# A change to a kernel

A Trainium2 kernel in raw Bass. Each change is traced through the code before it is run; then its result is given, and at the end why.

## The inputs

From the reference program:

~~~python
D_MODEL = 1024
BATCH = 1
SEQ = 256
DEPTH = 2
N_EVEN = (DEPTH + 1) // 2
N_ODD = DEPTH // 2
A_HEADS = 8
A_HEAD_DIM = 64
A_WIDTH = A_HEADS * A_HEAD_DIM
MOBA_BLOCK = 256
MOBA_TOPK = 3
Q_CHUNK = 64
ROPE_THETA = 10000.0
B_HEADS = 8
B_HEAD_K = 32
B_HEAD_V = 64
B_KEY_WIDTH = B_HEADS * B_HEAD_K
B_VAL_WIDTH = B_HEADS * B_HEAD_V
GLA_GATE_RANK = 16
GLA_GATE_NORM = 16.0
GLA_CHUNK = 64
MIX_WIDTH = A_WIDTH + B_VAL_WIDTH
EVEN_PROJ = 3 * A_WIDTH + 2 * B_KEY_WIDTH + B_VAL_WIDTH + GLA_GATE_RANK + B_VAL_WIDTH
EVEN_SPLITS = (
    A_WIDTH,
    2 * A_WIDTH,
    3 * A_WIDTH,
    3 * A_WIDTH + B_KEY_WIDTH,
    3 * A_WIDTH + 2 * B_KEY_WIDTH,
    3 * A_WIDTH + 2 * B_KEY_WIDTH + B_VAL_WIDTH,
    3 * A_WIDTH + 2 * B_KEY_WIDTH + B_VAL_WIDTH + GLA_GATE_RANK,
)
D_RNN = D_MODEL
RG_BLOCKS = 4
RG_BLOCK_W = D_RNN // RG_BLOCKS
RG_CONV = 4
LRU_C = 8.0
D_FF = 3 * D_MODEL
FFN_CONV = 3
NORM_EPS = 1e-6
NEG_INF = -1e30
_first_inputs = first_inputs
CHUNK = 64
def setup_inputs(seed=0):
    out = dict(first_inputs(seed))
    for name, value in second_inputs(seed + 1).items():
        if name != "x":
            out[name + "_2"] = value
    return out
def setup_inputs(seed=0):
    import zlib
    import numpy as np
    out = dict(_drawn_inputs(seed))
    spreads = {}
    factors = {'ffn_norm_g': 4.688,
     'od_b_a': 200.0,
     'od_b_x': 200.0,
     'ffn1_pre_2': 3.134,
     'ffn1_post_2': 4.589,
     'b_gate_2': 35.186,
     'b_pool_group_2': 8.0,
     'pool_scale_2': 10.591,
     'ffn2_pre_2': 3.468,
     'ffn2_post_2': 5.11,
     'od_conv_b': 49.92,
     'od_w_a': 39.024,
     'od_w_x': 24.424,
     'od_lambda': 35.2,
     'mix_post_2': 2.769,
     'od_w_in': 8.0,
     'od_conv_w': 8.0,
     'od_w_out': 8.0}
    for name, (base, spread) in spreads.items():
        noise = np.random.default_rng([zlib.crc32(name.encode()), seed]).standard_normal(out[name].shape)
        drawn = base * np.exp(spread * noise) if base else spread * noise
        out[name] = __import__('jax').numpy.asarray(drawn.astype(out[name].dtype))
    for name, factor in factors.items():
        out[name] = (out[name] * factor).astype(out[name].dtype)
    return out
~~~

## The kernel

This version passes the check below. Parts that the changes do not touch are left out, as marked.

~~~python
from contextlib import ExitStack
import numpy as np
import concourse.bass as bass
from concourse import mybir
from concourse.alu_op_type import AluOpType as ALU
F32 = mybir.dt.float32
F32R = mybir.dt.float32r
U32 = mybir.dt.uint32
ACT = mybir.ActivationFunctionType
AX_X = mybir.AxisListType.X
P = 128
T = 256
# ... lines 13 to 15 left out
HEADS = 8
# ... lines 17 to 22 left out
LEVELS = 8
# ... lines 24 to 38 left out
FIRST = [("ev_in", 13, 13), ("ev_out", 4, 4), events("up0", FF1), ("down0", 12, 7),
# ... lines 40 to 48 left out
FIRST_CHUNKS = _c
for _name, _nc, _ne in LAYER:
    C0[_name], E0[_name] = _c, _e
# ... lines 52 to 58 stand in the diff
HALF_STAGES = ["down0", "down1", "downA", "downB"]
CHUNKS = FIRST_CHUNKS + LAYERS2 * LAYER_CHUNKS
STREAM = CHUNKS + RING
# ... lines 62 to 75 left out
NPAR2 = _at
SCR = 48
Q_, K_, V_, BQ, BK, BV, BOG, GK = 0, 4, 8, 12, 14, 16, 20, 24
# ... lines 79 to 85 stand in the diff
YA, PIN, GA, GP, PRE2, ACC2, UU, INV = 0, 8, 16, 24, 32, 38, 41, 44
WIN, DIFF = 16, 20
XC, GB, RR, II, TMP = 0, 8, 16, 24, 32
class Signal:
    def __init__(self, sem, per_layer=0, base=0):
        self.sem, self.per_layer, self.base = sem, per_layer, base
# ... lines 92 to 97 left out
        self.sem, self.names, self.at = sem, names, 0
        assert len(set(names)) == len(names)
    def after(self, name, layer=0):
        n = self.names.index(name) + 1
        return self.sem, n + layer * len(self.names)
    def did(self, name):
        assert self.names[self.at % len(self.names)] == name, (self.names[self.at % len(self.names)], name)
        self.at += 1
        return self.sem, 1
class Relay:
    def __init__(self, sem, names):
        self.sem, self.names = sem, names
    def after(self, name, layer=0):
        return self.sem, self.names.index(name) + 1 + layer * len(self.names)
    def one(self):
        return self.sem, 1
class Chunk:
    def __init__(self, phase, n, layer=0):
        self.n, self.buf, self.phase, self.layer = n, n % 3, phase, layer
        self.number = C0[phase] + n + layer * LAYER_CHUNKS
        self.slot = self.number % RING
# ... lines 119 to 125 stand in the diff
    return [Chunk(phase, n, layer) for n in range(done, count)]
WIDE_COUNT, _w = {}, 0
for _layer, _stages in [(0, FIRST)] + [(_l, LAYER) for _l in range(LAYERS2)]:
# ... lines 129 to 133 left out
def program(nc, x_in, stream, par1_in, par2_in, ev_const, mask_const, mats, inv_in, out):
    with ExitStack() as ctx:
        def sb(name, shape, dt=F32):
            return ctx.enter_context(nc.sbuf_tensor(name, shape, dt))
        def sem(name):
            return ctx.enter_context(nc.semaphore(name))
# ... lines 140 to 144 left out
        with nc.sbuf_tensor("h_first", [P, 16, T], F32), nc.sbuf_tensor("h_spare", [P, 32, T], F32) as spare:
            pass
        hs = sb("h_split", [P, FF1, 2, T], F32R)
        scr = sb("scratch", [P, SCR, T])
        apart = sb("squares", [P, 4, T])
        sqb = apart[:, 0:2, :]
# ... lines 151 to 156 left out
        ps = ctx.enter_context(nc.psum_tensor("psum", [P, 8, 512], F32))
        IDENT, ONES, HEADONES = mat[:, 0, :], mat[:, 1, :], mat[:, 2, :]
        eps = small[:, 0:1]
        RINV = ps[:, 6, 0:T]
        STAT = ps[:, 7, 0:2]
        MEAN, MEAN_NEXT = ps[:, 4, 0:T], ps[:, 6, 0:T]
        RMS, UNRMS = apart[:, 2, :], apart[:, 3, :]
        eps_squared = small[:, 2:3]
        final_pre = small[:, 80:88]
        def S(a, n=1):
            return scr[:, a:a + n, :]
        def S1(a):
            return scr[:, a, :]
        def H(a, n=1):
            return spare[:, a:a + n, :]
# ... lines 172 to 175 left out
        pair_taken = sem("psum_pair_taken")
# ... lines 177 to 184 left out
        def round_chunk(act, n):
            if n < CHUNKS:
                act.wait_ge(landed[n % RAWS], n // RAWS * 16 + 16)
                act.activation(w_hi[:, n % RING, :], raw[:, n % RAWS, :], ACT.Copy).then_inc(hi_ready, 1)
# ... lines 189 to 199 left out
        def multiply(pe, c, tiles_, src, k0, nk, first, last, ready=None, blk0=0, signal=None, hooks={}):
# ... lines 201 to 205 left out
                    opens = first and k == 0 and (m == 0 or dst is not tiles_[0] and first == "apart")
# ... lines 207 to 214 left out
        def multiply_wide(pe, c, banks, src, k0, nk, first, last, ready=None, hooks={}):
# ... lines 216 to 232 left out
        def alternating(pe, first, second, src, nk, hi, lo, k0=0):
            both = (first, second)
            for c in both:
                pe.wait_ge(pair_taken, c.event + 1)
# ... lines 237 to 254 left out
        def bank(pair, tiles=2):
            return ps[:, pair, 0:tiles * T].rearrange("p (m t) -> p m t", m=tiles)
        def take_scaled(dve, c, dst, tiles=2):
            dve.wait_ge(chunk_done, c.number + 1)
            if c.wide:
                dve.wait_ge(up_right, WIDE_COUNT[c.number])
                dve.tensor_tensor(dst, ps[:, c.bank:c.bank + 2, 0:T], right_halves(c),
                                  ALU.add).then_inc(pair_taken, 2)
# ... lines 263 to 266 left out
            dve.tensor_tensor(dst, bank(c.bank, tiles), rinv[:, :].unsqueeze(1).to_broadcast([P, tiles, T]),
                              ALU.mult).then_inc(pair_taken, 1)
        def right_halves(c):
            return S({"pool_in": GP, "mixed": PIN}.get(c.phase, ACC) + 2 * (c.n % RING), 2)
        def copy_right(act, c):
            if c.wide:
                act.activation(right_halves(c), ps[:, c.bank:c.bank + 2, T:2 * T], ACT.Copy).then_inc(up_right, 1)
# ... lines 274 to 282 left out
        def sums_pe(pe, squares, opens, closes):
            for n, part in enumerate(squares):
                for h in range(2):
                    ins = pe.matmul(ps[:, 7, h:h + 1], part[:, h * P:(h + 1) * P], ONES[:, 0:1],
# ... lines 287 to 305 left out
        def residual_pool(pool, tr, l, gain=None):
# ... lines 307 to 312 left out
            for g in range(KT // 2):
                pool.tensor_tensor(x[:, 2 * g:2 * g + 2, :], x[:, 2 * g:2 * g + 2, :],
                                   UNRMS.unsqueeze(1).to_broadcast([P, 2, T]), ALU.mult).then_inc(*tr["resid"].one())
        def fold_dve(dve, both, at, signal):
            dve.wait_ge(*at)
            dve.tensor_tensor(both[:, 0, :], both[:, 0, :], both[:, 1, :], ALU.add).then_inc(*signal)
# ... lines 319 to 324 left out
        def rinv_pe(pe, tr, l):
            pe.wait_ge(*tr["stat"].after("inverse", l))
            for h in range(2):
                ins = pe.matmul(RINV[:, h * P:(h + 1) * P], small[:, 4 + h:5 + h].to_broadcast([P, P]), IDENT,
                                start=h == 0, stop=h == 1)
            ins.then_inc(*tr["stat"].one())
# ... lines 331 to 339 left out
        def pre_pe(pe, phases, tr, summed, l, mean=lambda: None, mean_at=0):
            for ph, n in phases:
                done = 0
                if ph == phases[0][0]:
# ... lines 344 to 346 left out
                    pe.wait_ge(pair_taken, c.last + 1)
# ... lines 348 to 351 left out
        def whole_pe(pe, ph, n, l, done=0):
            for c in chunks(ph, n, l, done):
                pe.wait_ge(pair_taken, c.last + 1)
# ... lines 355 to 381 left out
        def post_dve(dve, tr, gain, nxt, ngain, l, next_layer, last, resid):
            dve.wait_ge(*resid)
            dve.wait_ge(*tr["stat"].after("rms", l))
            for at, ks in enumerate(((0,), (1,), (2, 3), (4, 5), (6, 7))):
# ... lines 386 to 389 left out
                for j in ks:
                    dve.scalar_tensor_tensor(out=x[:, j, :], in0=S1(HB + j), scalar=gain[:, j:j + 1],
                                             in1=x[:, j, :], op0=ALU.mult, op1=ALU.add).then_inc(*tr["x"].one())
# ... lines 393 to 406 left out
        def final_act(act, tr, gain):
            for k in range(KT):
                ins = act.activation(S1(HB + k), x[:, k, :], ACT.Square, scale=gain[:, k:k + 1])
# ... lines 410 to 451 left out
        def out_pe(pe, phase, per, src, nk, hi, lo, l, k0=0, tr=None, post=None, done=2):
            if per == 1 and done == 2:
                alternating(pe, Chunk(phase, 0, l), Chunk(phase, 1, l), src, nk, hi, lo, k0)
            for g, cs, pair, event in groups(phase, per, l):
# ... lines 456 to 465 left out
                apart = tr is not None and g == 3
# ... lines 467 to 474 left out
        def tile_by_tile(pe, c, both, src, k0, nk, first, ready, tr, post, l, have=0):
# ... lines 476 to 497 left out
        def awake_pe(pe, src, n, k0=0):
# ... lines 499 to 505 left out
        def out_act(act, phase, per, tr, dst, l, nxt=None, gain=None):
            if nxt is None:
                act.activation(small[:, 6:7], eps, ACT.Sqrt)
            for g, cs, pair, event in groups(phase, per, l):
# ... lines 510 to 523 left out
                if nxt is not None:
                    split_hi(act, nxt, gain, 6)
                    act.wait_ge(*taken(event))
# ... lines 527 to 532 left out
                if dst is None:
                    act.wait_ge(*taken(event))
# ... lines 535 to 539 left out
        def out_dve(dve, phase, per, tr, dst, l, nxt=None, gain=None):
# ... lines 541 to 552 left out
            for g, cs, pair, event in groups(phase, per, l):
# ... lines 554 to 556 left out
                if g < 3 and per > 1:
                    dve.wait_ge(chunk_done, c.number + 1)
                    for m, bank_ in enumerate((pair, (pair + 1) % BANKS)):
                        evict(g, 1, m, bank(bank_, 1)).then_inc(*tr["half"].one())
                    for m, bank_ in enumerate((pair, (pair + 1) % BANKS)):
# ... lines 562 to 564 left out
                        dve.tensor_tensor(to, tile(bank_, 1).unsqueeze(1), to, ALU.add).then_inc(pair_taken, 1)
# ... lines 566 to 572 left out
                if g < 3:
                    dve.wait_ge(chunk_done, c.number + 1)
                    evict(g, 2, 0, bank(pair)).then_inc(pair_taken, 1)
# ... lines 576 to 586 left out
                evict(3, 1, 0, bank(pair, 1)).then_inc(*tr["tile6_taken"].one())
# ... lines 588 to 599 left out
                evict(3, 1, 1, bank(SPLIT, 1)).then_inc(pair_taken, 1)
# ... lines 601 to 617 left out
        def up_act(act, phase, n, tr, func, conv, pre, l, final=None):
            def gate(c, prev):
                s = (c.n - prev) % RING
                act.wait_ge(*(tr["gate"].count(c.n + 1 - prev, l) if conv else scaled(Chunk(phase, c.n - prev, l))))
# ... lines 622 to 628 left out
            def hi_pair(n):
                act.wait_ge(*tr["hidden"].count(n + 2, l))
                act.activation(hs[:, n:n + 2, 0, :], S(HID + n % RING, 2), ACT.Copy).then_inc(tr["hi"].sem, 2)
# ... lines 632 to 673 left out
        def up_dve(dve, phase, n, tr, conv, pre, l, post=None):
# ... lines 675 to 770 left out
        L = range(1, LEVELS + 1)
        J4 = range(4)
        ev_pe = Steps(sem("ev_pe"), ["z", "lv0a", "lv0b", "rot0"] +
                      sum(([f"rot{i}", f"lv{i}a", f"lv{i}b"] for i in (1, 2, 3)), []) +
                      ["score0", "lv4a", "lv4b", "score1", "lv5a", "lv5b", "bvT", "lv6a", "lv6b", "score2",
                       "score3", "lv7a", "lv7b", "lv8a", "lv8b",
# ... lines 777 to 779 left out
        ev_act = Steps(sem("ev_act"), ["abs", "ex", "ln"] + sum((decays[i] for i in range(1, 6)), []) +
# ... lines 781 to 784 left out
        soft = {j: [f"smask{j}", f"mx{j}_0", f"mx{j}_1", f"nmx{j}"] for j in J4}
        norm = {j: [f"rs{j}", f"pn{j}_0", f"pn{j}_1"] for j in J4}
# ... lines 787 to 793 stand in the diff
                       sum((beside[n] + level_names(n - 3) for n in range(4, 12)), []) +
# ... lines 795 to 802 stand in the diff
        od_act = Steps(sem("od_act"), ["a_0", "b_0", "a_1", "b_1", "hi0", "hi1", "a_2", "b_2", "hi2", "a_3", "b_3"] +
                       sum(ax_names[:2], []) + ["hi3"] + sum(ax_names[2:], []) +
                       sum(([f"a{h}", f"tanh{h}", f"a2{h}"] for h in G4), []) + [f"sqrt{h}" for h in G4] +
                       ["gelu0", "gelu1", "yhi0", "yhi1", "gelu2", "gelu3", "yhi2", "yhi3"])
        od_dve = Steps(sem("od_dve"), conv_names(0) + conv_names(1) + ["lo0", "lo1"] + conv_names(2) + ["lo2"] +
                       conv_names(3) + ["lo3"] + sum(([f"la{2 * h}", f"la{2 * h + 1}", f"ux{h}"] for h in G4), []) +
# ... lines 809 to 822 left out
        cv = {k: Signal(sem(f"cv_{k}"), 8) for k in ("u", "tap2", "tap1", "tap0", "z", "hi", "lo")}
        gate_sig = Signal(sem("gate_sigmoid"), 16)
# ... lines 825 to 839 stand in the diff
            pe.wait_ge(*taken(E0["ev_in"] + EV_Q + j))
            if j < 2:
                pe.wait_ge(*ev_dve.after("sel0b"))
# ... lines 843 to 849 stand in the diff
            pe.wait_ge(*ev_dve.after(f"smask{j - 1}" if j else "rope3"))
# ... lines 851 to 858 stand in the diff
            for m in range(2):
                ins = pe.matmul(ps[:, EV_GK, m * T:(m + 1) * T], scr[0:16, WGK, m * P:(m + 1) * P],
                                scr[0:16, GK, :], start=True, stop=True)
            ins.then_inc(*ev_pe.did("z"))
        def diagonal_pe(pe):
            pe.wait_ge(*ev_dve.after("qs"))
            for half_, b0 in (("a", 0), ("b", 4)):
                for h in range(b0, b0 + 4):
                    o, t = 32 * (h % 4), h // 4
                    for b in range(2):
                        ins = pe.matmul(level0(h, b), scr[o:o + 32, BK + t, b * P:(b + 1) * P],
# ... lines 870 to 887 stand in the diff
                gates_pe(pe)
                diagonal_pe(pe)
            if 4 <= n < 8:
                rotated_pe(pe, n - 4)
            if n in (8, 9, 11):
                scores_pe(pe, n - 8)
# ... lines 894 to 900 stand in the diff
                pe.wait_ge(*ev_act.after("bvt"))
                scores_pe(pe, 2)
        def transposed(pe, src, name, bank0):
            for th in range(2):
                for j in range(4):
                    ins_ = pe.transpose(ps[:, bank0 + th, j * P:(j + 1) * P],
                                        scr[:, src + j, th * P:(th + 1) * P], IDENT)
            ins_.then_inc(*ev_pe.did(name))
        def attention_pe(pe):
            prob = S(PROB, 12).rearrange("p a t -> p (a t)").rearrange("p (h c) -> p h c", h=HEADS)
            def probs_transposed(heads, name, shift=0):
                for h in heads:
                    for b in range(3):
# ... lines 914 to 919 stand in the diff
            pe.wait_ge(*ev_act.after("sel8b"))
            values_pe(pe, H(DECAY, 12), apart[:, :, :], "gpv", 4)
            pe.wait_ge(*ev_act.after("pt"))
# ... lines 923 to 926 left out
            pe.wait_ge(*ev_act.after("gsq"))
            pe.wait_ge(*ev_dve.after("go"))
            probs_transposed((6, 7), "pTc")
            for j in range(4):
                for b in range(2):
                    c = (2 * j + b) * 2
                    ins = pe.matmul(ps[:, 4, c:c + 2], H(EBUF + j)[:, 0, b * P:(b + 1) * P],
                                    HEADONES[:, 0:P:64], start=True, stop=True)
            ins.then_inc(*ev_pe.did("gst"))
            pe.wait_ge(*ev_act.after("vt"))
# ... lines 937 to 939 left out
            spread = H(MBUF, 4).rearrange("p a t -> p (a t)")
            for j in range(4):
                for b in range(2):
                    c = (2 * j + b) * P
                    ins = pe.matmul(ps[:, 4 + j // 2, (j % 2) * T + b * P:(j % 2) * T + (b + 1) * P],
                                    spread[:, c:c + P], IDENT, start=True, stop=True)
            ins.then_inc(*ev_pe.did("gspread"))
            pe.wait_ge(*ev_act.after("ohi"))
# ... lines 948 to 951 left out
            pe.wait_ge(pair_taken, c.event + 1)
            pe.wait_ge(lo_ready, c.number + 1)
            attended_tile_pe(pe, c, 0, tile(c.bank, 0))
            pe.wait_ge(*ev_dve.after("gn3"))
            attended_tile_pe(pe, c, 1, tile(SPLIT, 0))
        def attended_pe(pe, g, k0, nk):
            c = Chunk("ev_out", g)
            pe.wait_ge(pair_taken, c.event + 1)
# ... lines 960 to 967 left out
        def gated_pe(pe):
            for g in range(3):
                c = Chunk("ev_out", g)
                multiply(pe, c, pair_tiles(c.bank), hs, 4, 4, False, True, lambda k: ev_dve.after("glo"),
                         blk0=8, signal=(chunk_done, 1))
        def values_pe(pe, weights_t, values_t, name, bank0=0):
            wt = weights_t.rearrange("p a t -> p (a t)").rearrange("p (h c) -> p h c", h=HEADS)
            vt = values_t.rearrange("p (a b) t -> p a (b t)", a=2)
            for h in range(HEADS):
# ... lines 977 to 979 left out
                ins = pe.matmul(ps[o:o + 64, bank0 + h // 2, P:T], v1, wt[:, h, T:T + P], start=False, stop=True)
            ins.then_inc(*ev_pe.did(name))
        def exps_act(act, j):
            prob = S(PROB, 12).rearrange("p a t -> p (a t)").rearrange("p (h c) -> p h c", h=HEADS)
            act.wait_ge(*ev_dve.after(f"nmx{j}"))
            for n, name in enumerate(exps[j]):
                i, h = n // 2, 2 * j + n % 2
                lo_, hi_ = P * i, P + 2 * P * i
                act.activation(prob[:, h, lo_:hi_], prob[:, h, lo_:hi_], ACT.Exp, scale=0.125,
                               bias=small[:, 16 + 8 * i + h:17 + 8 * i + h],
                               accum_out=small[:, 32 + 8 * i + h:33 + 8 * i + h]).then_inc(*ev_act.did(name))
        def beside_act(act, n):
            if n == 3:
                act.wait_ge(*ev_dve.after("z1"))
                act.activation(sqb[:, :, :], S(GK, 2), ACT.Abs).then_inc(*ev_act.did("abs"))
                act.wait_ge(*ev_act.after("abs"))
                act.activation(sqb[:, :, :], sqb[:, :, :], ACT.Exp, scale=-1.0).then_inc(*ev_act.did("ex"))
                act.wait_ge(*ev_act.after("ex"))
                act.activation(sqb[:, :, :], sqb[:, :, :], ACT.Ln, bias=small[:, 1:2]).then_inc(*ev_act.did("ln"))
# ... lines 999 to 1003 left out
                exps_act(act, n - 8)
            if 4 <= n < 11:
# ... lines 1006 to 1025 stand in the diff
            n = 2 ** (i - 1)
            F = S(GK, 2).rearrange("p a (b s n) -> p (a b) s n", s=2, n=n)
            E = H(EBUF + 2 * (i % 2), 2).rearrange("p a (b s n) -> p (a b) s n", s=2, n=n)
            act.wait_ge(*ev_dve.after(f"al{i}"))
            act.activation(E[:, :, 1, :], F[:, :, 1, :], ACT.Exp).then_inc(*ev_act.did(f"er{i}"))
            act.activation(E[:, :, 0, :], E[:, :, 0, :], ACT.Exp).then_inc(*ev_act.did(f"el{i}"))
        def attention_act(act):
            vt = S(VT, 4).rearrange("p (a b) t -> p a (b t)", a=2)
            decay = H(DECAY, 12).rearrange("p a t -> p (a t)").rearrange("p (h c) -> p h c", h=HEADS)
            act.wait_ge(*ev_dve.after("l_abs"))
# ... lines 1036 to 1045 stand in the diff
            act.wait_ge(*ev_pe.after("gpv"))
            act.activation(H(EBUF, 4), ps[:, 4:8, 0:T], ACT.Square).then_inc(*ev_act.did("gsq"))
            act.wait_ge(*ev_pe.after("vT"))
            act.activation(vt, ps[:, 0:2, :], ACT.Copy).then_inc(*ev_act.did("vt"))
            act.activation(small[:, 6:7], eps, ACT.Sqrt)
            act.wait_ge(*ev_pe.after("gst"))
            act.activation(small[:, 32:48], ps[:, 4, 0:16], ACT.Sqrt, bias=eps).then_inc(*ev_act.did("grms"))
            c = Chunk("ev_in", 12)
            act.wait_ge(chunk_done, c.number + 1)
            refill_hi(act, c)
            act.wait_ge(*ev_pe.after("pv"))
            act.activation(hs[:, 0:4, 0, :], ps[:, 0:4, 0:T], ACT.Copy).then_inc(*ev_act.did("ohi"))
            act.wait_ge(*ev_dve.after("gm"))
            act.activation(hs[:, 4:8, 0, :], S(OB, 4), ACT.Copy).then_inc(*ev_act.did("ghi"))
        def odd_act(act):
# ... lines 1061 to 1064 left out
            def last_tap(g):
                act.wait_ge(*taken(xr[g].event))
                for t, nm in enumerate("ab"):
                    k = 2 * g + t
                    act.activation(S1(XC + k), S1(TMP + 2 * xr[g].slot + t), ACT.Identity,
                                   scale=par1[:, PAR1["odw"] + 4 * k + 3:PAR1["odw"] + 4 * k + 4],
                                   bias=par1[:, PAR1["odb"] + k:PAR1["odb"] + k + 1]).then_inc(*A.did(f"{nm}_{g}"))
            def xr_high(g):
                act.wait_ge(*od_dve.after(f"b3_{g}"))
                act.activation(hs[:, 8 + 2 * g:10 + 2 * g, 0, :], S(XC + 2 * g, 2), ACT.Copy)\
                   .then_inc(*A.did(f"hi{g}"))
            def sigmoids(j):
# ... lines 1077 to 1081 left out
                for t, (dst, b, nm) in enumerate(((RR, "ba", "r"), (II, "bx", "i"))):
                    act.activation(S1(dst + j), tile(AXBANKS[j % 4], t), ACT.Sigmoid,
                                   bias=par1[:, PAR1[b] + j:PAR1[b] + j + 1]).then_inc(*A.did(f"{nm}{j}"))
            def gelu(c, g):
                act.wait_ge(*taken(c.event))
# ... lines 1087 to 1147 left out
        def hybrid_act(act, l):
# ... lines 1149 to 1165 left out
            def hi(n):
                act.wait_ge(*cv["z"].count(n + 1, l))
                act.activation(hs[:, n:n + 1, 0, :], S(ACC2 + n % 3), ACT.Copy).then_inc(*cv["hi"].one())
# ... lines 1169 to 1179 left out
            for at, (kind, n) in enumerate(MIXED):
# ... lines 1181 to 1199 left out
            for g in G4:
# ... lines 1201 to 1205 left out
                act.activation(hs[:, 16 + 2 * g:18 + 2 * g, 0, :], S(PRE2 + 2 * pair, 2), ACT.Copy)\
                   .then_inc(*PL["hi"].one())
            for g in G4:
# ... lines 1209 to 1212 left out
                act.activation(hs[:, 2 * g:2 * g + 2, 0, :], S(YA + 2 * g, 2), ACT.Copy)\
                   .then_inc(*PO["hi"].one())
        def rope_dve(dve, j):
            qk, rot = S(Q_ + 2 * j, 2), S(ROT, 2)
# ... lines 1217 to 1223 stand in the diff
            dve.wait_ge(*ev_dve.after(f"rcos{j}"))
            dve.tensor_tensor(qk, qk, rot, ALU.add).then_inc(*ev_dve.did(f"rope{j}"))
        def maxima_dve(dve, j):
            prob = S(PROB, 12).rearrange("p a t -> p (a t)").rearrange("p (h c) -> p h c", h=HEADS)
# ... lines 1228 to 1234 stand in the diff
            dve.reduce_max(small[:, 24 + 2 * j:26 + 2 * j], two[:, :, P:3 * P], AX_X)\
               .then_inc(*ev_dve.did(f"mx{j}_1"))
# ... lines 1237 to 1239 left out
        def normalise_dve(dve, j):
            prob = S(PROB, 12).rearrange("p a t -> p (a t)").rearrange("p (h c) -> p h c", h=HEADS)
            sums = small[:, 32:48].rearrange("p (i h) -> p i h", i=2)[:, :, 2 * j:2 * j + 2]
            dve.wait_ge(*ev_act.after(exps[j][-1]))
            dve.reciprocal(sums, sums).then_inc(*ev_dve.did(f"rs{j}"))
            dve.wait_ge(*ev_dve.after(f"rs{j}"))
            for i, (a, b) in enumerate(((0, P), (P, 3 * P))):
                two = prob[:, 2 * j:2 * j + 2, a:b]
                dve.tensor_tensor(two, two, small[:, 32 + 8 * i + 2 * j:34 + 8 * i + 2 * j].unsqueeze(2)
                                  .to_broadcast([P, 2, b - a]), ALU.mult).then_inc(*ev_dve.did(f"pn{j}_{i}"))
        lv = S(LVMASK, 4).bitcast(U32).rearrange("p a t -> p (a t)").rearrange("p (i c) -> p i c", c=P)
        def halves(ap, n):
            return ap.rearrange("p a (b s n) -> p (a b) s n", s=2, n=n)
# ... lines 1253 to 1259 stand in the diff
            if i:
                n = 2 ** (i - 1)
                mask = lv[:, i, :].rearrange("p (m s n) -> p m s n", s=2, n=n)[:, :, 1, :]
                for b in range(2):
                    dst = decay[:, b0:b0 + 4, 2 * b * P:(2 * b + 1) * P]\
# ... lines 1265 to 1271 stand in the diff
                    dst, lv[:, i, :].unsqueeze(1).unsqueeze(1).to_broadcast([P, 4, 2, P]),
                    ps[:, 4:8, t * T:(t + 1) * T].rearrange("p h (b t) -> p h b t", t=P))
            ins.then_inc(*V.did(f"sel{i}{half_}"))
        def boundary(dve, i):
            V = ev_dve
            n = 2 ** (i - 1)
# ... lines 1278 to 1295 stand in the diff
            F, E = halves(S(GK, 2), n), halves(H(EBUF + 2 * (i % 2), 2), n)
            M, K = halves(H(MBUF + 2 * (i % 2), 2), n), halves(S(BK, 2), n)
            if i > 2:
                dve.wait_ge(*ev_pe.after(f"lv{i - 2}b"))
            dve.wait_ge(*ev_act.after(f"el{i}"))
            dve.tensor_tensor(M[:, :, 0, :], E[:, :, 0, :], K[:, :, 0, :], ALU.mult).then_inc(*V.did(f"ml{i}"))
            dve.tensor_tensor(F[:, :, 1, :], F[:, :, 1, :], F[:, :, 0, n - 1:n].to_broadcast([P, T // n, n]),
                              ALU.add).then_inc(*V.did(f"f{i}"))
# ... lines 1304 to 1313 stand in the diff
            if n == 1:
                lam = par1[:, PAR1["lam"]:PAR1["lam"] + 8]
                dve.scalar_tensor_tensor(out=small[:, 48:56], in0=lam, scalar=-1.0, in1=lam, op0=ALU.mult, op1=ALU.max)\
                   .then_inc(*V.did("l_abs"))
                dve.wait_ge(*taken(E0["ev_in"]))
                dve.tensor_scalar(S(BQ, 2), S(BQ, 2), 32 ** -0.5, None, ALU.mult).then_inc(*V.did("qs"))
            if n == 3:
                dve.wait_ge(*ev_pe.after("z"))
                for m in range(2):
                    dve.tensor_scalar(S1(GK + m), ps[:, EV_GK, m * T:(m + 1) * T],
                                      par1[:, PAR1["bgk"] + m:PAR1["bgk"] + m + 1], None, ALU.add)\
                       .then_inc(*V.did(f"z{m}"))
                dve.wait_ge(decay_zero, 2)
                dve.wait_ge(*ev_pe.after("lv0b"))
                select_half(dve, 0, "a", 0)
                select_half(dve, 0, "b", 4)
            if n == 4:
                dve.wait_ge(*ev_act.after("abs"))
                dve.tensor_scalar(S(GK, 2), S(GK, 2), 0.0, 1.0 / 16, ALU.min, ALU.mult).then_inc(*V.did("mn"))
                dve.wait_ge(*V.after("mn"))
                dve.wait_ge(*ev_act.after("ln"))
                dve.scalar_tensor_tensor(out=S(GK, 2), in0=sqb[:, :, :], scalar=-1.0 / 16, in1=S(GK, 2),
                                         op0=ALU.mult, op1=ALU.add).then_inc(*V.did("g"))
# ... lines 1337 to 1345 left out
        def attention_dve(dve):
            V = ev_dve
            dve.wait_ge(*ev_act.after("gsq"))
            dve.tensor_copy(S(OB, 4), ps[:, 4:8, 0:T]).then_inc(*V.did("go"))
            pt = S(PT, 12).rearrange("p a t -> p (a t)").rearrange("p (h c) -> p h c", h=HEADS)
            for n, (name, h, b0) in enumerate((("pTb", 4, 2), ("pTc", 6, 6))):
                dve.wait_ge(*ev_pe.after(name))
                dve.tensor_copy(pt[:, h:h + 2, :], ps[:, b0:b0 + 2, 0:3 * P]).then_inc(*V.did(f"pt{n}"))
            dve.wait_ge(*ev_act.after("grms"))
            dve.reciprocal(small[:, 32:48], small[:, 32:48]).then_inc(*V.did("gri"))
            dve.wait_ge(*V.after("gri"))
            dve.tensor_copy(H(MBUF, 4).rearrange("p a t -> p (a t)").rearrange("p (c n) -> p c n", n=64),
                            small[:, 32:48].unsqueeze(2).to_broadcast([P, 16, 64])).then_inc(*V.did("gexp"))
            dve.wait_ge(*ev_act.after("ohi"))
            dve.tensor_tensor(hs[:, 0:4, 1, :], ps[:, 0:4, 0:T], hs[:, 0:4, 0, :].bitcast(F32), ALU.subtract)\
               .then_inc(*V.did("olo"))
            dve.wait_ge(*ev_pe.after("gspread"))
# ... lines 1363 to 1370 left out
            dve.wait_ge(*ev_act.after("ghi"))
# ... lines 1372 to 1375 left out
            def step(name, ins):
                ins.then_inc(*V.did(name))
                dve.wait_ge(*V.after(name))
            dve.wait_ge(*ev_act.after("lam_ex"))
# ... lines 1380 to 1390 left out
        def odd_dve(dve):
# ... lines 1392 to 1397 left out
            def conv(g):
                dve.wait_ge(*od_act.after(f"b_{g}"))
                for d in (1, 2, 3):
                    for t, nm in enumerate("ab"):
# ... lines 1402 to 1405 left out
                        dve.scalar_tensor_tensor(out=scr[:, XC + k, d:T], in0=scr[:, TMP + 2 * xr[g].slot + t, 0:T - d],
                                                 scalar=par1[:, w:w + 1], in1=scr[:, XC + k, d:T],
                                                 op0=ALU.mult, op1=ALU.add).then_inc(*V.did(f"{nm}{d}_{g}"))
# ... lines 1409 to 1434 left out
            def decay(h):
# ... lines 1436 to 1446 left out
            for h in G4:
                dve.wait_ge(*od_act.after(f"a2{h}"))
                dve.scalar_tensor_tensor(out=S(RR + 2 * h, 2), in0=S(XC + 2 * h, 2), scalar=1.0,
                                         in1=S(RR + 2 * h, 2), op0=ALU.add, op1=ALU.mult).then_inc(*V.did(f"v{h}"))
# ... lines 1451 to 1487 left out
        def hybrid_dve(dve, l):
# ... lines 1489 to 1507 left out
            for g in G4:
# ... lines 1509 to 1512 left out
                src = S(PIN + 2 * g, 2)
                for s in range(g + 1):
                    d = 2 ** s
                    dst = S(WIN + 2 * (s % 2), 2)
                    dve.tensor_copy(dst[:, :, 0:d], src[:, :, 0:d]).then_inc(*pool_dve.did(f"w{g}_{s}"))
# ... lines 1518 to 1520 left out
                    src = dst
# ... lines 1522 to 1563 left out
            for g in G4:
# ... lines 1565 to 1568 left out
                dve.tensor_tensor(S(YA + 2 * g, 2), bank(c.bank), S(GA + 2 * g, 2), ALU.mult)\
                   .then_inc(pair_taken, 1)
                refill_lo(dve, c)
            c = Chunk("pool", 0, l)
            for g in G4:
# ... lines 1574 to 1578 left out
                for t in range(2):
                    k = 2 * g + t
                    ins = dve.tensor_scalar(S1(PRE2 + 2 * pair + t), tile((E0["pool"] + g + l * LAYER_EVENTS) % BANKS, t),
                                            par2all[:, l, PAR2["bp"] + k:PAR2["bp"] + k + 1],
                                            par2all[:, l, PAR2["ps"] + k:PAR2["ps"] + k + 1], ALU.add, ALU.mult)
                ins.then_inc(pair_taken, 1)
# ... lines 1585 to 1590 left out
            for g in G4:
# ... lines 1592 to 1594 left out
                dve.tensor_tensor(pre, bank(c.bank), S(GP + 2 * g, 2), ALU.mult).then_inc(pair_taken, 1)
                dve.wait_ge(*taken(c.event))
                dve.tensor_tensor(S(YA + 2 * g, 2), S(YA + 2 * g, 2), pre, ALU.add).then_inc(*PO["m"].one())
# ... lines 1598 to 1627 left out
                sp.dma_start(out[:, 2 * g:2 * g + 2, :], x[:, 2 * g:2 * g + 2, :]).then_inc(out_landed, 16)
            sp.wait_ge(out_landed, 16 * 4)
        @block.gpsimd
# ... lines 1631 to 1643 stand in the diff
            residual_pool(pool, PN["final"], 0, gains("final"))
            for l in range(LAYERS2):
                residual_pool(pool, PN["postA"], l)
                residual_pool(pool, PN["postM"], l)
                if l + 1 < LAYERS2:
                    residual_pool(pool, PN["postB"], l)
        @block.tensor
        def _(pe):
# ... lines 1652 to 1658 stand in the diff
                         signal=(chunk_done, 1),
                         hooks={3: lambda: mean_pe(pe, N["mixnorm0"], start_dve.after("fold"), 0)} if n == 1 else {})
# ... lines 1661 to 1689 left out
            for l in range(LAYERS2):
# ... lines 1691 to 1701 left out
                for g in G4:
                    event = E0["pool"] + g + l * LAYER_EVENTS
                    pe.wait_ge(pair_taken, event + 1)
# ... lines 1705 to 1833 left out
def pack_stream(i):
    s = np.zeros((STREAM, P, BLOCKS * P), np.float32)
    at = [0]
# ... lines 1837 to 1843 left out
    two = [(2 * g, 2 * g + 1) for g in range(4)]
# ... lines 1845 to 1908 left out
def constants(wgk2):
    half_ = 32
# ... lines 1911 to 1921 left out
    mb = masks[:, 0:2].reshape(P, 2 * T)
    mb[:, 0:P] = mb[:, 2 * P:3 * P] = np.where(k <= q, 0.0, -1e30)
    masks[:, 0:2] = mb.reshape(P, 2, T)
    lv = np.zeros((P, LEVELS, P), np.uint32)
# ... lines 1926 to 1956 left out
~~~

## The check

Each version is built for the chip and then run in the instruction-level simulator with its race detector on. The run must end, and the outputs must be finite and agree with the reference within bounds. A version can fail by a data race, a semaphore race, a deadlock, NaN or inf, wrong values, a read of memory that it has not written, or a refusal by the build. The simulator fills memory that was never written with NaN and refuses most reads of bytes that still belong to an earlier tile. The race detector takes semaphore waits and drains, with what follows from them, as order. Queue order serves between TensorE's matmuls and transposes, except in the row-tile case below; on another engine it does not order a compute instruction's write after an earlier compute instruction's read, whatever the distance. It also counts as data races, when nothing orders them, two engines on one PSUM bank and 32-partition quadrant, reads included; two matmuls from different row tiles of one tiling mode into one bank and quadrant; and two Pool instructions in which different Q7 cores both read or both write the same 16 partitions, the cores being counted from each operand's start partition. A wait on an engine's compute instruction covers its earlier compute instructions. Most reads of SBUF or PSUM bytes last written under another tensor's name are refused, padding included.

## Change 1, to the kernel above

~~~diff
--- before.py
+++ after.py
@@ -52,7 +52,7 @@
     _c, _e = _c + _nc, _e + _ne
 LAYER_CHUNKS = _c - FIRST_CHUNKS
 LAYER_EVENTS = sum(n for _, _, n in LAYER)
-BANKS = 4
+BANKS, EVBANKS = 4, 2
 SPLIT, AXBANKS = 5, (4, 5, 6, 7)
 OUT_STAGES = ["ev_out", "down0", "od_out", "down1", "downA", "w_o", "downB"]
 POST_STAGES = OUT_STAGES[4:]
@@ -79,7 +79,7 @@
 WGK, COS, SIN, PERM, ROT = 25, 26, 27, 28, 30
 PROB, VT, MBMASK, LVMASK = 26, 38, 42, 44
 PT, OB = 0, 12
-MBUF, EBUF, QD, DECAY, APART = 0, 4, 8, 12, 24
+MBUF, EBUF, QD, DECAY = 0, 4, 8, 12
 EV_TILES = (BQ, BK, GK, Q_, Q_ + 2, K_, K_ + 2, BV, BV + 2, BOG, BOG + 2, V_, V_ + 2)
 EV_GK, EV_Q = 2, 3
 PRE, ACC, GEL, HID, HB = 0, 8, 16, 20, 24
@@ -119,7 +119,7 @@
         wide = WIDE.get(phase, ())
         self.wide = n in wide
         self.event = E0[phase] + n + layer * LAYER_EVENTS + sum(w < n for w in wide)
-        self.bank = self.event % BANKS
+        self.bank = self.event % (EVBANKS if phase == "ev_in" else BANKS)
         assert not self.wide or self.bank % 2 == 0, phase
         self.last = self.event + 1 if self.wide else self.event
 def chunks(phase, count, layer=0, done=0):
@@ -787,7 +787,7 @@
         ropes = {j: [f"rsin{j}", f"rcos{j}", f"rope{j}"] for j in J4}
         def level_names(i):
             return ([f"ml{i}", f"f{i}"] + ([f"al{i + 1}"] if i < LEVELS else []) +
-                    sum(([f"mr{i}{h}"] + ([f"sel{i - 1}{h}"] if 1 < i < 7 else []) for h in "ab"), []))
+                    [f"mr{i}"] + ([f"sel{i - 1}{h}" for h in "ab"] if 1 < i < 7 else []))
         beside = {4: ropes[0], 5: ropes[1], 6: ropes[2], 7: ropes[3], 8: soft[0], 9: soft[1] + norm[0],
                   10: soft[2] + norm[1], 11: soft[3] + norm[2]}
         ev_dve = Steps(sem("ev_dve"), ["l_abs", "qs", "z0", "z1", "sel0a", "sel0b", "mn", "g", "al1"] +
@@ -795,8 +795,6 @@
                        norm[3] + ["go", "pt0", "pt1", "gri", "gexp", "olo"] +
                        [f"gn{j}" for j in J4] + ["gm", "glo"] + LAMN)
         decay_zero = sem("decay_weights_zeroed")
-        apart_zero = sem("queries_apart_zeroed")
-        apart_ready = sem("queries_apart_copied")
         def conv_names(g):
             return [f"{t}{d}_{g}" for d in (1, 2, 3) for t in "ab"]
         ax_names = [[f"r{j}", f"i{j}"] for j in range(8)]
@@ -825,15 +823,13 @@
         pool_step = Signal(sem("pool_step_done"), 3)
         PL = {k: Signal(sem(f"pool_{k}"), 4) for k in ("hi", "lo")}
         PO = {k: Signal(sem(f"pool_out_{k}"), 4) for k in ("m", "hi", "lo")}
-        def qd(t):
-            return H(QD, 4).rearrange("p (t a) x -> p t (a x)", t=2)[:, t, :]
+        def queries(i):
+            return H(QD + i % 2)[:, 0, :]
         def level0(h, b):
             at = h // 4 * T + b * P
             return ps[:, 4 + h % 4, at:at + P]
-        def level(t, b):
-            return ps[:, 4 + t, b * T:(b + 1) * T]
-        def heads_apart(t):
-            return H(APART + 4 * t, 4)
+        def level(t, b, n=P // 2):
+            return ps[:, 4:8, (2 * t + b) * n:(2 * t + b + 1) * n]
         def selected(i, half_):
             return (ev_act if i > 5 else ev_dve).after(f"sel{i}{half_}")
         def rotated_pe(pe, j):
@@ -843,7 +839,7 @@
             if j > 1:
                 pe.wait_ge(*ev_dve.after(f"rsin{j - 2}"))
             for t in range(2):
-                ins = pe.matmul(ps[:, 6 + j % 2, t * T:(t + 1) * T], scr[:, PERM, 0:P], S1(Q_ + 2 * j + t),
+                ins = pe.matmul(ps[:, 2 + j % 2, t * T:(t + 1) * T], scr[:, PERM, 0:P], S1(Q_ + 2 * j + t),
                                 start=True, stop=True)
             ins.then_inc(*ev_pe.did(f"rot{j}"))
         def scores_pe(pe, j):
@@ -851,8 +847,8 @@
             for h in (2 * j, 2 * j + 1):
                 o = 64 * (h % 2)
                 q, k = scr[o:o + 64, Q_ + j, :], scr[o:o + 64, K_ + j, :]
-                pe.matmul(ps[:, 6 + h % 2, 0:P], q[:, 0:P], k[:, 0:P], start=True, stop=True)
-                ins = pe.matmul(ps[:, 6 + h % 2, P:3 * P], q[:, P:T], k, start=True, stop=True)
+                pe.matmul(ps[:, 2 + h % 2, 0:P], q[:, 0:P], k[:, 0:P], start=True, stop=True)
+                ins = pe.matmul(ps[:, 2 + h % 2, P:3 * P], q[:, P:T], k, start=True, stop=True)
             ins.then_inc(*ev_pe.did(f"score{j}"))
         def gates_pe(pe):
             pe.wait_ge(*taken(E0["ev_in"] + EV_GK))
@@ -870,18 +866,17 @@
                                         scr[o:o + 32, BQ + t, b * P:(b + 1) * P], start=True, stop=True)
                 ins.then_inc(*ev_pe.did(f"lv0{half_}"))
         def level_pe(pe, i):
+            pe.wait_ge(*ev_dve.after(f"mr{i}"))
+            pe.wait_ge(*selected(i - 1, "b"))
+            blocks, n = (1, P) if i == LEVELS else (2, P // 2)
             for t, half_ in enumerate("ab"):
-                pe.wait_ge(*ev_dve.after(f"mr{i}{half_}"))
-                pe.wait_ge(*selected(i - 1, half_))
-                q = qd(t)
-                k = spare[:, MBUF + 2 * (i % 2) + t, :]
-                if i == LEVELS:
-                    ins = pe.matmul(ps[:, 4 + t, :], k[:, 0:P], q, start=True, stop=True)
-                else:
-                    q = q.rearrange("p (h b x) -> p h b x", h=4, b=2)
-                    for b in range(2):
-                        ins = pe.matmul(level(t, b).rearrange("p (h x) -> p h x", h=4),
-                                        k[:, b * P:(b + 1) * P], q[:, :, b, :], start=True, stop=True)
+                for b in range(blocks):
+                    for h in range(4):
+                        o = 32 * h
+                        k = spare[o:o + 32, MBUF + 2 * (i % 2) + t, b * P:(b + 1) * P]
+                        q = queries(i)[o:o + 32, t * P + b * n:t * P + (b + 1) * n]
+                        at = (blocks * t + b) * n
+                        ins = pe.matmul(ps[:, 4 + h, at:at + n], k, q, start=True, stop=True)
                 ins.then_inc(*ev_pe.did(f"lv{i}{half_}"))
         def beside_pe(pe, n):
             if n == 3:
@@ -894,7 +889,7 @@
             if n == 10:
                 pe.wait_ge(*ev_dve.after("smask1"))
                 pe.wait_ge(*taken(E0["ev_in"] + 8))
-                transposed(pe, BV, "bvT", 6)
+                transposed(pe, BV, "bvT", 2)
             if n >= 5:
                 level_pe(pe, n - 4)
             if n == 10:
@@ -914,6 +909,7 @@
                         ins_ = pe.transpose(ps[:, h - shift, b * P:(b + 1) * P], prob[:, h, b * P:(b + 1) * P], IDENT)
                 ins_.then_inc(*ev_pe.did(name))
             pe.wait_ge(*ev_dve.after("pn1_1"))
+            pe.wait_ge(*ev_dve.after("smask3"))
             pe.wait_ge(*taken(E0["ev_in"] + 12))
             probs_transposed(range(0, 4), "pTa")
             pe.wait_ge(*ev_dve.after("smask3"))
@@ -1006,20 +1002,20 @@
                 decays_act(act, n - 2)
             if n == 9:
                 act.wait_ge(*ev_pe.after("bvT"))
-                act.activation(apart[:, :, :].rearrange("p (a b) t -> p a (b t)", a=2), ps[:, 6:8, :], ACT.Copy)\
+                act.activation(apart[:, :, :].rearrange("p (a b) t -> p a (b t)", a=2), ps[:, 2:4, :], ACT.Copy)\
                    .then_inc(*ev_act.did("bvt"))
         def select_act(act, i):
             n = 2 ** (i - 1)
             decay = H(DECAY, 12).rearrange("p a t -> p (a t)").rearrange("p (h c) -> p h c", h=HEADS)
             act.wait_ge(*ev_dve.after("sel5b"))
             for t, half_ in enumerate("ab"):
-                act.wait_ge(*ev_pe.after(f"lv{i}{half_}"))
+                act.wait_ge(*ev_pe.after(f"lv{i}b"))
                 if i > 6:
                     act.wait_ge(*ev_act.after(f"sel{i - 1}{half_}"))
                 for b in range(2):
                     for m in range(P // 2 // n):
                         s0, t0 = 2 * n * m, 2 * b * P + 2 * n * m + n
-                        src = level(t, b)[s0:s0 + n, :].rearrange("p (h m x) -> p h m x", h=4, x=n)[:, :, m, :]
+                        src = level(t, b)[s0:s0 + n, :, m * n:(m + 1) * n]
                         ins = act.activation(decay[s0:s0 + n, 4 * t:4 * t + 4, t0:t0 + n], src, ACT.Copy)
                 ins.then_inc(*ev_act.did(f"sel{i}{half_}"))
         def decays_act(act, i):
@@ -1036,10 +1032,9 @@
             act.activation(small[:, 56:64], small[:, 48:56], ACT.Exp, scale=-1.0).then_inc(*ev_act.did("lam_ex"))
             act.activation(S(BOG, 4), S(BOG, 4), ACT.Silu).then_inc(*ev_act.did("silu"))
             for t, half_ in enumerate("ab"):
-                act.wait_ge(*ev_pe.after(f"lv8{half_}"))
+                act.wait_ge(*ev_pe.after("lv8b"))
                 act.wait_ge(*ev_act.after(f"sel7{half_}"))
-                act.activation(decay[:, 4 * t:4 * t + 4, P:2 * P], ps[:, 4 + t, :].rearrange("p (h t) -> p h t", h=4),
-                               ACT.Copy).then_inc(*ev_act.did(f"sel8{half_}"))
+                act.activation(decay[:, 4 * t:4 * t + 4, P:2 * P], ps[:, 4:8, t * P:(t + 1) * P], ACT.Copy).then_inc(*ev_act.did(f"sel8{half_}"))
             pt = S(PT, 12).rearrange("p a t -> p (a t)").rearrange("p (h c) -> p h c", h=HEADS)
             act.wait_ge(*ev_pe.after("pTa"))
             act.activation(pt[:, 0:4, :], ps[:, 0:4, 0:3 * P], ACT.Copy).then_inc(*ev_act.did("pt"))
@@ -1217,7 +1212,7 @@
             dve.wait_ge(*ev_pe.after(f"rot{j}"))
             if j:
                 dve.wait_ge(*ev_dve.after(f"rope{j - 1}"))
-            dve.tensor_tensor(rot, ps[:, 6 + j % 2, :].rearrange("p (b t) -> p b t", b=2),
+            dve.tensor_tensor(rot, ps[:, 2 + j % 2, :].rearrange("p (b t) -> p b t", b=2),
                               S(SIN).to_broadcast([P, 2, T]), ALU.mult).then_inc(*ev_dve.did(f"rsin{j}"))
             dve.tensor_tensor(qk, qk, S(COS).to_broadcast([P, 2, T]), ALU.mult)\
                .then_inc(*ev_dve.did(f"rcos{j}"))
@@ -1228,7 +1223,7 @@
             two = prob[:, 2 * j:2 * j + 2, :]
             mb = S(MBMASK, 2).rearrange("p a t -> p (a t)")[:, 0:3 * P]
             dve.wait_ge(*ev_pe.after(f"score{j}"))
-            dve.tensor_tensor(two, ps[:, 6:8, 0:3 * P], mb.unsqueeze(1).to_broadcast([P, 2, 3 * P]), ALU.add)\
+            dve.tensor_tensor(two, ps[:, 2:4, 0:3 * P], mb.unsqueeze(1).to_broadcast([P, 2, 3 * P]), ALU.add)\
                .then_inc(*ev_dve.did(f"smask{j}"))
             dve.wait_ge(*ev_dve.after(f"smask{j}"))
             dve.reduce_max(small[:, 16 + 2 * j:18 + 2 * j], two[:, :, 0:P], AX_X).then_inc(*ev_dve.did(f"mx{j}_0"))
@@ -1253,7 +1248,7 @@
         def select_half(dve, i, half_, b0):
             V = ev_dve
             decay = H(DECAY, 12).rearrange("p a t -> p (a t)").rearrange("p (h c) -> p h c", h=HEADS)
-            dve.wait_ge(*ev_pe.after(f"lv{i}{half_}"))
+            dve.wait_ge(*ev_pe.after(f"lv{i}b"))
             if i:
                 dve.wait_ge(*V.after(f"sel{i - 1}{half_}"))
             t = b0 // 4
@@ -1265,7 +1260,7 @@
                         .rearrange("p h (m s n) -> p h m s n", s=2, n=n)[:, :, :, 1, :]
                     ins = dve.copy_predicated(
                         dst, mask.unsqueeze(1).to_broadcast([P, 4, P // 2 // n, n]),
-                        level(t, b).rearrange("p (h m n) -> p h m n", h=4, n=n))
+                        level(t, b).rearrange("p h (m n) -> p h m n", n=n))
             else:
                 dst = decay[:, b0:b0 + 4, :].rearrange("p h (b t) -> p h b t", t=P)[:, :, 0:3:2, :]
                 ins = dve.copy_predicated(
@@ -1278,18 +1273,14 @@
             F, E = halves(S(GK, 2), n), halves(H(EBUF + 2 * (i % 2), 2), n)
             dve.wait_ge(*(V.after(f"f{i - 1}") if i > 1 else V.after("g")))
             if i > 2:
-                dve.wait_ge(*V.after(f"mr{i - 2}b"))
+                dve.wait_ge(*V.after(f"mr{i - 2}"))
             dve.tensor_tensor(E[:, :, 0, :], F[:, :, 0, n - 1:n].to_broadcast([P, T // n, n]), F[:, :, 0, :],
                               ALU.subtract).then_inc(*V.did(f"al{i}"))
-        def right(dve, i, t, half_):
+        def right(dve, i):
             n = 2 ** (i - 1)
-            E = H(EBUF + 2 * (i % 2) + t).rearrange("p a (m s n) -> p (a m) s n", s=2, n=n)
-            dve.wait_ge(*ev_pe.after(f"lv{i - 1}{half_}"))
-            dve.tensor_tensor(
-                qd(t).rearrange("p (h m n) -> p h m n", h=4, n=n),
-                E[:, :, 1, :].unsqueeze(1).to_broadcast([P, 4, P // n, n]),
-                heads_apart(t).rearrange("p h (m s n) -> p h m s n", s=2, n=n)[:, :, :, 1, :], ALU.mult)\
-               .then_inc(*ev_dve.did(f"mr{i}{half_}"))
+            E, Q = halves(H(EBUF + 2 * (i % 2), 2), n), halves(S(BQ, 2), n)
+            dve.tensor_tensor(queries(i).rearrange("p (m n) -> p m n", n=n), E[:, :, 1, :], Q[:, :, 1, :],
+                              ALU.mult).then_inc(*ev_dve.did(f"mr{i}"))
         def level_dve(dve, i):
             V = ev_dve
             n = 2 ** (i - 1)
@@ -1304,10 +1295,10 @@
             if i < LEVELS:
                 boundary(dve, i + 1)
             if i == 1:
-                dve.wait_ge(apart_ready, 8)
-            for t, half_ in enumerate("ab"):
-                right(dve, i, t, half_)
-                if 1 < i < 7:
+                dve.wait_ge(*V.after("qs"))
+            right(dve, i)
+            if 1 < i < 7:
+                for t, half_ in enumerate("ab"):
                     select_half(dve, i - 1, half_, 4 * t)
         def beside_dve(dve, n):
             V = ev_dve
@@ -1631,13 +1622,6 @@
         def _(pool):
             pool.memset(H(MBUF, 4), 0.0).then_inc(decay_zero, 1)
             pool.memset(H(DECAY, 12), 0.0).then_inc(decay_zero, 1)
-            pool.memset(H(APART, 8), 0.0).then_inc(apart_zero, 1)
-            pool.wait_ge(*ev_dve.after("qs"))
-            pool.wait_ge(apart_zero, 1)
-            for t in range(2):
-                for h in range(4):
-                    pool.tensor_copy(heads_apart(t)[32 * h:32 * h + 32, h, :], scr[32 * h:32 * h + 32, BQ + t, :])\
-                        .then_inc(apart_ready, 1)
             pool.wait_ge(*ev_dve.after("glo"))
             pool.dma_start(S(INV, 4), inv_in).then_inc(inv_landed, 16)
             pool.wait_ge(inv_landed, 16)
@@ -1652,7 +1636,7 @@
             pe.sem_inc(pair_taken, BANKS)
             for n in range(13):
                 c = Chunk("ev_in", n)
-                pe.wait_ge(pair_taken, c.event + 1)
+                pe.wait_ge(pair_taken, c.event + 1 + BANKS - EVBANKS)
                 pe.wait_ge(lo_ready, c.number + 1)
                 multiply(pe, c, [tile(c.bank, 0)] if n == EV_GK else pair_tiles(c.bank), xs, 0, KT, True, True,
                          (lambda k: N["mixnorm0"]["lo"].count(k + 1)) if n == 0 else None,
~~~

### Trace

1. Hunks in order.
 - Constants: `EVBANKS = 2`; `APART` dropped.
 - `Chunk.bank`: `ev_in` uses `event % 2`, so PSUM banks 0 and 1.
 - `level_names`: one `mr{i}` in place of two, then both `sel`.
 - Two Pool semaphores removed.
 - `queries(i)` at `H(QD + i % 2)` replaces `qd`; `level(t, b)` becomes 64 columns of each of banks 4 to 7; `heads_apart` removed.
 - Rotation, scores and `bvT`: banks 6, 7 become 2, 3, in writers and readers.
 - `level_pe`: 32-row matmuls, head h into bank 4+h.
 - `pTa` gains a wait on `smask3`.
 - ACT and DVE selects wait for `lv{i}b` and read the new layout.
 - `boundary` and `right`: one `mr`, and the wait on the previous level leaves `right`.
 - `level_dve` waits `qs` at level 1.
 - Pool: `APART` memset and copies removed.
 - PE: `pair_taken` wait becomes `c.event + 1 + BANKS - EVBANKS`.

2. Can an `ev_in` chunk overwrite an unevicted pair? `pe.sem_inc(pair_taken, BANKS)` starts the count at 4. Event 0 waits 3, event 1 waits 4, event 2 waits 5 (event 0 evicted), event 7 waits 10 (events 0 to 5), event 12 waits 15 (events 0 to 10). Bank n%2 was last used by event n-2, and that eviction is covered on every trip. `take_scaled` reads `c.bank`, so it follows.

3. The next phase: `ev_out` starts at event 13, bank 13 % 4 = 1, waiting for 14, which means only events 0 to 9. Event 11 also sat in bank 1. Is it out? `attention_pe` has `pe.wait_ge(*taken(E0["ev_in"] + 12))` before `pTa`, and all the later output matmuls follow on PE. That covers all thirteen.

4. Banks 2 and 3, in use order. `z` is written to `ps[:, EV_GK]`, bank 2, where no chunk now lies. DVE reads it at `z0`, `z1`; `rot0` (bank 2) waits `sel0b`, which stands after `z1`. `rot1` goes to bank 3; `rot2` waits `rsin0`, `rot3` waits `rsin1`. `score0` waits `rope3`, past all `rsin`. `score1` waits `smask0`; `bvT` waits `smask1`; `score2` follows the PE wait on ACT's `bvt`; `score3` waits `smask2`. `pTa` writes banks 0 to 3 and now waits `smask3`, the last read of 2 and 3. Each write follows the other engine's last read, so the bank × quadrant collision of the Trainium skill's PSUM page is not met. Scores keep row 0 in bank 2 and row 64 in bank 3 on every trip, so no bank mixes those row tiles.

5. Banks 4 to 7. `level_pe` puts head h, rows 32h, into bank 4+h; `level0` does the same with `32 * (h % 4)` and `4 + h % 4`. Thus each bank sees one 32-row tile. Level i waits `selected(i - 1, "b")`: level 1 `sel0b`, level 6 `sel5b` on DVE, level 7 `sel6b` on ACT, level 8 `sel7b`. Both halves share the four banks; could half a be read while half b is written? Every reader waits `lv{i}b`. ACT's first select waits `sel5b`, so DVE and ACT do not meet there. `gpv` waits `sel8b`. Nothing open.

6. Shapes. Level 1 (n=1): E right half [P, 256, 1], BQ the same, `queries` [P, 256]. PE takes 64 columns at `t * P + b * 64`, output at (2t+b)·64, ending at 256; `level` names those columns. Level 5 (n=16): the select views [P, 4, 4, 16] on destination, mask and source. Level 7 (n=64) on ACT: m=0, partitions 0 to 63, columns 0 to 63. Level 8: blocks=1, 128 columns at t·128, read as `ps[:, 4:8, t * P:(t + 1) * P]`. Query feature rows 32h pair with key rows 32h, as in `level0`. Dropping the zero-padded copies keeps the same sum over 32 rows.

7. `queries` reuse: `right(i)` overwrites what `level_pe(i-2)` read, and its own wait is gone. `level_dve` keeps `dve.wait_ge(*ev_pe.after(f"lv{i - 2}b"))` for i>2, ahead of `right`. For level 3 that is `lv1b`; levels 1 and 2 have fresh slots. Closed for 8 too, by `lv6b`.

8. E and BQ. `right(i)` reads `er{i}`'s output; the wait on `el{i}` covers the earlier `er{i}`. ACT rewrites that slot at `er{i+2}` after `al{i+2}`, which waits `mr{i}`. BQ is scaled at `qs`; level 1 waits it, and the Trainium skill's VectorE page says a same-engine read after write is not safe unaided. BQ is later overwritten by `go` (scratch 12 to 15): `go` waits `gsq`, from `gpv`, from `sel8b`, from `lv8b`, from `mr8`. Ordered.

9. Signal order for `Steps.did`: `level_names(2)` gives `ml2, f2, al3, mr2, sel1a, sel1b`; the code issues ml, f, `boundary(3)`, `right`, then selects a and b. Level 1 ends at `mr1`; level 8 has no `al`. They match.

10. Removed Pool block: Pool still memsets MBUF and DECAY, and DVE waits `decay_zero` 2. `queries` is written whole before PE reads it. No printed reader of H(24) to H(31) remains in this phase.

11. Does the shallower ring deadlock? PE's chunk n needs eviction n-2. DVE's side work for n needs PE's side work for n, and PE's needs `mr{n-4}` from DVE's n-1. Trip 5: `lv1` needs `mr1` (DVE 4), and chunk 5 needs eviction 3. Trip 10: `lv6` needs `mr6` and `sel5b` (DVE 9), the latter needing `lv5b` (PE 9). Trip 12: eviction 10 needs DVE 9, which asks for `score1` and `el6`. No cycle in these. The earliest eviction needs the inverse norm, for which `mean_pe` makes the mean on PE; it must be issued before chunk 2's wait. `mean_pe` is hooked into chunk 1, but some lines of this loop are left out, so this remains a risk and not a finding.

12. Weighing: no race, wrong index or unwritten read was found. The riskiest new access is `right` writing `queries(i)` without its old wait, closed by the `lv{i - 2}b` wait in `level_dve`. The one open point is a possible hang at chunk 2 on unprinted lines. The forecast is a pass.

Verdict before the run: it passes the check (chance of passing: 77 in 100).

### Result

The version passed the check. It also gave the right result on a Trainium2 chip.

## Why change 1 passed

A near version failed with a data race:

~~~text
PsumBankConflict: PSUM bank conflict (core 0): DVE READ(psum) and the earlier PE WRITE(psum) both use PSUM bank 4, partitions 0-31, and nothing orders them: the earlier instruction is PE instruction #300 and engine DVE is only synchronized with PE instructions through #295.
Prior Instruction I-485 :  PE Matmult out=[dt.float32@psum_set+2240:[[4096, 128], [1, 64]]] in=[dt.float32@h_spare_set+2496:[[8192, 32], [1, 64]], dt.float32@h_spare_set+896:[[8192, 32], [1, 128]]] start_tensor_calc=True stop_tensor_calc=True tile_size=(32, 128) tile_position=(0, 0) 
[cut]
~~~

From that version to this one:

~~~diff
--- before.py
+++ after.py
@@ -1010,5 +1010,5 @@
             act.wait_ge(*ev_dve.after("sel5b"))
             for t, half_ in enumerate("ab"):
-                act.wait_ge(*ev_pe.after(f"lv{i}{half_}"))
+                act.wait_ge(*ev_pe.after(f"lv{i}b"))
                 if i > 6:
                     act.wait_ge(*ev_act.after(f"sel{i - 1}{half_}"))
@@ -1033,5 +1033,5 @@
             act.activation(S(BOG, 4), S(BOG, 4), ACT.Silu).then_inc(*ev_act.did("silu"))
             for t, half_ in enumerate("ab"):
-                act.wait_ge(*ev_pe.after(f"lv8{half_}"))
+                act.wait_ge(*ev_pe.after("lv8b"))
                 act.wait_ge(*ev_act.after(f"sel7{half_}"))
                 act.activation(decay[:, 4 * t:4 * t + 4, P:2 * P], ps[:, 4:8, t * P:(t + 1) * P], ACT.Copy).then_inc(*ev_act.did(f"sel8{half_}"))
@@ -1249,5 +1249,5 @@
             V = ev_dve
             decay = H(DECAY, 12).rearrange("p a t -> p (a t)").rearrange("p (h c) -> p h c", h=HEADS)
-            dve.wait_ge(*ev_pe.after(f"lv{i}{half_}"))
+            dve.wait_ge(*ev_pe.after(f"lv{i}b"))
             if i:
                 dve.wait_ge(*V.after(f"sel{i - 1}{half_}"))
~~~

The riskiest edit is the layout of the level products. Before the change, half `t` had its own bank, `ps[:, 4 + t, ...]`, so a reader could start after its own half. Now head h of both halves goes to `ps[:, 4 + h, at:at + n]`, so half b still writes the banks from which half a is read. `dve.wait_ge(*ev_pe.after(f"lv{i}b"))` in `select_half` closes this, as do the matching ACT waits in `select_act` and before `sel8`.

The near version waited for `lv{i}{half_}`. Its message names a PE write at `psum_set+2240`: bank 4 starts at 2048, so column 192, which is (2t+b)·64 with t = 1, b = 1, head 0. Operands +2496 (slot 9, column 192) and +896 (slot 3, column 128) give an odd level. That matmul is the fifth of half b; four others lie between #295 and #300, so #295 fits the end of half a. The DVE read is not named; likely `sel{i}a` of level 1, 3 or 5. The printed part of the message names no ACT pair, so the ACT waits rest on the same rule by reading.

The deciding rule, in the message and in the Trainium skill's PSUM page, goes by bank and 32-partition quadrant, not by column. In the other direction, `pe.wait_ge(*selected(i - 1, "b"))` holds the next level back until both halves are read.

The trace in hindsight. The forecast was right. Step 5 decided it: it asked whether half a could be read while half b is written, and closed that with the `lv{i}b` wait, which is the wait that the near version lacks. Recounted: event 7 waits 10 after a start of 4, so events 0 to 5; level 6 needs `mr6` and `sel5b` from DVE's trip 9. Step 11 left chunk 2 open on unprinted lines; the simulator pass settles there that chunk 2 does not hang.

To carry over. When a change of layout puts two separately signalled halves into the same PSUM banks and 32-partition quadrants, check that every reader on another engine is ordered against the writes of both halves, here by a wait for the last write of both, even where the columns are disjoint.
